# A change to a kernel

A Trainium2 kernel in raw Bass. Each change is traced through the code before it is run; then its result is given, and at the end why.

## The inputs

From the reference program:

~~~python
D_MODEL = 2048
BATCH = 1
SEQ = 256
DEPTH = 2
GRID_W = 64
CTX_LEN = 256
D_MLSTM = D_MODEL // 2
N_MLSTM_HEADS = 4
MLSTM_HEAD_DIM = D_MLSTM // N_MLSTM_HEADS
MLSTM_CHUNK = 64
QK_CONV = 3
N_DIR = 2
D_POOL = D_MODEL - D_MLSTM
POOL_WINDOWS = (2, 4, 8, 16)
N_POOL_GROUPS = len(POOL_WINDOWS)
POOL_GROUP_DIM = D_POOL // N_POOL_GROUPS
N_GATE = 2 * N_DIR * N_MLSTM_HEADS
N_IN_EVEN = 5 * D_MLSTM + N_GATE + 2 * D_POOL
EVEN_SPLITS = (D_MLSTM, 2 * D_MLSTM, 3 * D_MLSTM, 4 * D_MLSTM, 5 * D_MLSTM,
               5 * D_MLSTM + N_GATE, 5 * D_MLSTM + N_GATE + D_POOL)
D_SGU = D_MODEL
N_SGU_HEADS = 8
SGU_HEAD_DIM = D_SGU // N_SGU_HEADS
SGU_CHUNK = 128
N_IN_ODD = 3 * D_SGU
N_EVEN = (DEPTH + 1) // 2
N_ODD = DEPTH // 2
DEEPNORM_ALPHA = (2.0 * DEPTH) ** 0.25
DEEPNORM_BETA = (8.0 * DEPTH) ** -0.25
LN_EPS = 1e-5
DEPTH_2 = 1
N_MEM = 256
RET_HEADS = 8
RET_QK_DIM = 128
RET_V_DIM = 256
D_RET_QK = RET_HEADS * RET_QK_DIM
D_RET_V = RET_HEADS * RET_V_DIM
def setup_inputs(seed=0):
    out = dict(first_inputs(seed))
    for name, value in second_inputs(seed + 1).items():
        if name != "x":
            out[name + "_2"] = value
    return out
def setup_inputs(seed=0):
    import zlib
    import numpy as np
    out = dict(_drawn_inputs(seed))
    spreads = {}
    factors = {'ctx': 5.785,
     'c_ctx': 3.019,
     'ada_b': 4.972,
     'conv_qk': 4.685,
     'b_igate': 200.0,
     'b_fgate': 2.854,
     'mh_norm_g': 8.0,
     'pool_scale': 8.0,
     'sgu_ln_g': 8.0,
     'sgu_ln_b': 8.0,
     'b_sp': 7.042,
     'norm_mix_w_2': 7.474,
     'ret_gn_w_2': 8.0,
     'rnn_conv_b_2': 8.0,
     'rg_b_a_2': 38.954,
     'rg_b_x_2': 29.124,
     'norm_xa_w_2': 8.0,
     'norm_mem_w_2': 8.0,
     'norm_ffn_w_2': 19.94,
     'ffn_conv_b_2': 39.084,
     'final_norm_w_2': 20.14}
    for name, (base, spread) in spreads.items():
        noise = np.random.default_rng([zlib.crc32(name.encode()), seed]).standard_normal(out[name].shape)
        drawn = base * np.exp(spread * noise) if base else spread * noise
        out[name] = __import__('jax').numpy.asarray(drawn.astype(out[name].dtype))
    for name, factor in factors.items():
        out[name] = (out[name] * factor).astype(out[name].dtype)
    return out
~~~

## The kernel

This version passes the check below. Parts that the changes do not touch are left out, as marked.

~~~python
from contextlib import ExitStack
import numpy as np
import concourse.bass as bass
import concourse.mybir as mybir
F32 = mybir.dt.float32
F32R = mybir.dt.float32r
I32 = mybir.dt.int32
ALU = mybir.AluOpType
ACT = mybir.ActivationFunctionType
AX = mybir.AxisListType.X
P = 128
T = 256
D = 2048
DC = D // P
NCOL = 512
KU = 2
UNIT = KU * NCOL
RING = 4
MLSTM_H, MLSTM_D = 4, 256
POOL_G = 4
POOL_WINDOWS = (2, 4, 8, 16)
GRID_W = 64
SGU_H, SGU_CHUNK = 8, 128
RET_H, RET_QK, RET_V = 8, 128, 256
XA_H, XA_D = 4, 512
FF = 5632
# ... lines 27 to 32 stand in the diff
PI_BELOW = 3.1415925
PARAM_COLUMNS = [
# ... lines 35 to 41 stand in the diff
for _name, _n in PARAM_COLUMNS:
    COL[_name] = _at
# ... lines 44 to 74 stand in the diff
    Stage("mlstm_z", "w_mlstm_z", "F", 1, act=2, dve=1, ready=1),
    Stage("pool_z", "w_pool_z", "F", 1, act=2, dve=1, ready=1),
# ... lines 77 to 102 left out
    _s.ready = int(_s.ready)
# ... lines 104 to 107 left out
    ACT_DONE[_s.name], DVE_DONE[_s.name] = _a, _d
STAGE = {_s.name: _s for _s in STAGES}
# ... lines 110 to 116 stand in the diff
    ("ffn_norm", 1, 1, 0), ("ffn_pair", 0, 8, 8), ("final", 1, 1, 1),
]
BEFORE, AFTER = {}, {}
_c = dict(pe=0, act=0, dve=0)
for _name, *_n in SECTIONS:
    BEFORE[_name] = dict(_c)
    _c = {k: _c[k] + n for k, n in zip(("pe", "act", "dve"), _n)}
    AFTER[_name] = dict(_c)
PAIR = dict(mem=8, ctx=16, lat=24, even_out=28, sgu=36, odd_out=40, mix=48, ret_proj=52, rnn_proj=56, mix_out=60,
            xa=68, xa_o=72, ffn=80, ffn_down=91)
class Steps:
    def __init__(self, eng, own, sems):
        self.eng, self.own, self.sems, self.at, self.n = eng, own, sems, 0, 0
    def wait(self, **need):
        for k, n in need.items():
            self.eng.wait_ge(self.sems[k], BEFORE[SECTIONS[self.at][0]][k] + n)
    def done(self, instruction):
        instruction.then_inc(self.sems[self.own], 1)
        self.n += 1
    def end(self, name):
        assert SECTIONS[self.at][0] == name, (name, SECTIONS[self.at])
        before, after = BEFORE[name][self.own], AFTER[name][self.own]
# ... lines 139 to 142 left out
    def __init__(self):
        self.v, self.i, self.step = 0, None, 0
    def add(self, n=1):
# ... lines 146 to 150 left out
    before = [c.v for c, _ in counts]
# ... lines 152 to 161 left out
def build(nc, t):
    ctx = ExitStack()
    with ctx:
# ... lines 165 to 167 left out
        def sb(name, shape, dt=F32):
# ... lines 169 to 173 left out
        w_hi = sb("w_hi", [P, RING, KU, NCOL], F32R)
        w_lo = sb("w_lo", [P, RING, KU, NCOL], F32R)
        a_hi = sb("a_hi", [P, DC, T], F32R)
        a_lo = sb("a_lo", [P, DC, T], F32R)
# ... lines 178 to 180 left out
        def wk(name, shape, offset, dt=F32):
            assert offset + int(np.prod(shape[1:])) * 4 <= 88 * 1024, name
# ... lines 183 to 189 stand in the diff
        cond_silu = wk("cond_silu", [P, DC, 2], 80 * K + 128)
# ... lines 191 to 203 stand in the diff
        qf = wk("qf", [P, 8, T], 40 * K)
        va = wk("va", [P, 2, MLSTM_H, VA], 48 * K)
        h_feat = wk("h_feat", [P, 8, T], 48 * K)
        state_at = 48 * K + 2 * MLSTM_H * VA * 4
        state = wk("state", [P, 8, 2, VA], state_at)
        h_tok_at = state_at + 16 * VA * 4
        h_tok = wk("h_tok", [P, 2, 4 * MLSTM_D], h_tok_at)
        k_tok = wk("k_tok", [P, 2, 4 * MLSTM_D], h_tok_at)
        mask_at = h_tok_at + 8 * K
        mask = wk("mask", [P, 2, 2, T], mask_at)
        pool_mat = wk("pool_mat", [P, POOL_G, P], mask_at + 4 * K)
        pool_tok = wk("pool_tok", [P, 2, 1024], 32 * K)
        pool_feat = wk("pool_feat", [P, 8, T], 40 * K)
        pool_y = wk("pool_y", [P, 8, T], 32 * K)
        pool_w = wk("pool_w", [P, 8, T], state_at)
        sgu_tok = wk("sgu_tok", [P, 2, D], 32 * K)
        sgu_s = wk("sgu_s", [P, DC, T], 48 * K)
        w_sp = wk("w_sp", [P, SGU_H, P], 64 * K)
        b_sp = wk("b_sp", [P, SGU_H, P], 68 * K)
        row_sum = wk("row_sum", [P, SGU_H, P], 72 * K)
# ... lines 224 to 227 left out
        ang_i = wk("ang_i", [P, T], 87 * K, I32)
# ... lines 229 to 243 left out
        prm = sb("prm", [P, N_PARAM])
        ident = sb("ident", [P, P])
        ones = sb("ones", [P, P])
        pick = sb("pick", [4, 4, P])
        mod = sb("mod", [P, 96, 2])
# ... lines 249 to 262 left out
        msc = ctx.enter_context(nc.psum_tensor("msc", [P, 4, NCOL], F32))
        def flat(tile):
            return tile[:].rearrange("p a b -> p (a b)")
        def col(name, c):
            return prm[:, bass.ds(COL[name] + c, 1)]
        def acc_f(g):
            return acc[:, 2 * g:2 * g + 2, :].rearrange("p a b -> p (a b)")
        def sem(name):
            return ctx.enter_context(nc.semaphore(name))
        raw_landed = [sem(f"raw_landed{i}") for i in range(RING)]
        hi_done, lo_done, unit_used = sem("hi_done"), sem("lo_done"), sem("unit_used")
        acc_free, ada_free = sem("acc_free"), sem("ada_free")
# ... lines 275 to 287 stand in the diff
        @block.sync
        def _(sp):
            for q in range(4):
                nc.sync.dma_start(mem[:, 4 * q:4 * q + 4, :], t["mem"][:, 4 * q:4 * q + 4, :]).then_inc(mem_in[q], 16)
            nc.sync.dma_start(prm[:], t["params"]).then_inc(consts_in, 16)
            nc.sync.dma_start(ident[:], t["ident"]).then_inc(consts_in, 16)
            nc.sync.dma_start(ones[:], t["ones"]).then_inc(consts_in, 16)
            nc.sync.dma_start(pick[:], t["pick"]).then_inc(consts_in, 16)
            nc.sync.dma_start(cond[:], t["cond"]).then_inc(cond_in, 16)
# ... lines 297 to 308 stand in the diff
            for stage in STAGES:
                if stage.name == "mem_v":
                    sp.wait_ge(pair_ready, PAIR["mem"])
# ... lines 312 to 318 stand in the diff
                    sp.wait_ge(pe_step, AFTER["mlstm"]["pe"])
                    nc.sync.dma_start(pool_w[:], t["pool_w"]).then_inc(pool_in, 16)
                if stage.name == "sgu_v":
                    sp.wait_ge(pe_step, AFTER["pool"]["pe"])
                    nc.sync.dma_start(w_sp[:], t["w_sp"]).then_inc(sgu_in, 16)
                    nc.sync.dma_start(b_sp[:], t["b_sp"]).then_inc(sgu_in, 16)
                if stage.name == "ret_k":
                    sp.wait_ge(dve_step, AFTER["angles"]["dve"])
                    nc.sync.dma_start(decay[:], t["decay"]).then_inc(ret_in, 16)
                if stage.name == "rnn_x":
                    sp.wait_ge(unit_used, used(STAGE["ret_proj"]))
                    nc.sync.dma_start(rg_w[:], t["rg_w"]).then_inc(rg_in, 16)
                if stage.name == "xa_q":
                    sp.wait_ge(pair_ready, PAIR["mix_out"])
                    sp.wait_ge(kv_stored[0], 16 * 5)
                    sp.wait_ge(kv_stored[1], 16 * 5)
                    nc.sync.dma_start(flat(xa_kf), t["mem_k"]).then_inc(xa_in, 16)
                    nc.sync.dma_start(flat(xa_vt), t["mem_v"]).then_inc(xa_in, 16)
                load(stage)
            sp.wait_ge(dve_step, AFTER["final"]["dve"])
            nc.sync.dma_start(t["out"], y_out[:]).then_inc(y_stored, 16)
            sp.wait_ge(y_stored, 16)
        @block.tensor
        def _(pe):
            steps = Steps(pe, "pe", step_sems)
            pe.sem_inc(unit_used, RING)
            pe.sem_inc(acc_free, 2)
            pe.sem_inc(ada_free, 3)
            def run(name, hi, lo, ready, batch=0, between=None):
                stage = STAGE[name]
# ... lines 349 to 368 stand in the diff
                            between()
                        if first:
                            pe.wait_ge(acc_free, i * 2 + (stage.g0 + g + 1))
                        if batch and g == 0 and KU * k % batch == 0:
                            pe.wait_ge(pair_ready, ready + KU * k // batch + 1)
                        pe.wait_ge(lo_done, i * stage.n + (u + 1 + RING))
                        for c in range(KU):
                            kc = KU * k + c
                            begin, end = first and c == 0, last and c == KU - 1
                            if stage.mode == "F":
                                for m in range(4):
# ... lines 380 to 382 left out
                                    pe.matmul(out, wh, hi[:, kc, :], start=(begin and m % 2 == 0), stop=False,
                                              skip_group_check=True)
                                    pe.matmul(out, wh, lo[:, kc, :], start=False, stop=False,
                                              skip_group_check=True)
# ... lines 387 to 396 left out
                        mm.then_inc(unit_used, 1)
# ... lines 398 to 415 left out
            steps.end("cond")
            steps.end("mem_pair")
# ... lines 418 to 444 stand in the diff
                        mm = pe.transpose(msc[:, 0, 8 * r + 4 * tt:8 * r + 4 * tt + 4],
# ... lines 446 to 490 stand in the diff
                d, h = divmod(r, 4)
                for j in range(2):
                    for kc in range(2):
                        pe.matmul(msc[:, 0, j * T:(j + 1) * T], kf[:, 2 * h + kc, j * P:(j + 1) * P],
                                  qf[:, 2 * h + kc, :], start=(j == 0 and kc == 0), stop=(kc == 1),
                                  skip_group_check=True)
# ... lines 497 to 641 left out
            for h in range(XA_H):
# ... lines 643 to 655 left out
                if h >= 1:
                    pe.wait_ge(pair_ready, PAIR["xa"] + h)
# ... lines 658 to 672 left out
        def walk(stage, i, split, epilogues, last=False):
# ... lines 674 to 681 stand in the diff
                for i in range(stage.iters):
                    yield i, i == stage.iters - 1
# ... lines 684 to 687 left out
        def _(act):
            steps = Steps(act, "act", step_sems)
            done, dve = Count(), Count()
            def split(stage, i, j):
                u = stage.u0 + j
                slot = u % RING
                act.wait_ge(raw_landed[slot], i * (stage.n // RING * 16) + 16 * (u // RING + 1))
                act.wait_ge(unit_used, i * stage.n + (u + 1))
                nc.scalar.copy(w_hi[:, slot], raw[:, slot]).then_inc(hi_done, 1)
# ... lines 697 to 715 stand in the diff
            both = flat(buf_a)
            def to_buffer(func, scale=1.0):
                def group(i, g):
                    nc.scalar.activation(both, acc_f(g), func, scale=scale).then_inc(acc_free, 1)
# ... lines 720 to 722 left out
            def to_slab(slab, func=ACT.Copy, scale=1.0):
                def group(i, g):
                    nc.scalar.activation(flat(slab)[:, bass.ds(i * (8 * T) + g * (4 * T), 4 * T)], acc_f(g), func,
                                         scale=scale).then_inc(acc_free, 1)
# ... lines 727 to 789 left out
            def store(dst, tokens):
                def group(i, g):
# ... lines 792 to 799 left out
                    nc.scalar.dma_start(out, src).then_inc(kv_stored[g], 16)
# ... lines 801 to 815 left out
            def values(i, g):
# ... lines 817 to 819 left out
                mm.then_inc(acc_free, 1)
# ... lines 821 to 850 stand in the diff
            steps.end("lat_gates")
            for r in range(8):
                d, h = divmod(r, 4)
                steps.wait(dve=3 * r + 1)
                for j in range(2):
                    mm = nc.scalar.activation(buf_b[:, j, :], buf_a[:, j, :], ACT.Exp,
                                              bias=columns[:, (4 + d) * 2 + j, h:h + 1])
# ... lines 858 to 1023 left out
        def _(dve):
# ... lines 1025 to 1027 left out
            def split(stage, i, j):
                u = stage.u0 + j
                slot = u % RING
                dve.wait_ge(hi_done, i * stage.n + (u + 1))
                vec.tensor_tensor(w_lo[:, slot], raw[:, slot], w_hi[:, slot].bitcast(F32),
                                  ALU.subtract).then_inc(lo_done, 1)
# ... lines 1034 to 1039 stand in the diff
                    group(i, g)
# ... lines 1041 to 1047 stand in the diff
                def group(i, g):
                    act_at.add(n)
# ... lines 1050 to 1056 left out
            def pair(hi, lo, make, name, before=None):
                def low(q):
                    steps.wait(act=q + 1)
                    vec.tensor_tensor(lo[:, 2 * q:2 * q + 2, :], buf_a[:, 2 * (q % 2):2 * (q % 2) + 2, :],
                                      hi[:, 2 * q:2 * q + 2, :].bitcast(F32), ALU.subtract).then_inc(pair_ready, 1)
# ... lines 1062 to 1081 left out
            def log1p(out, e, t1, t2):
                vec.tensor_scalar(t1, e, 2.0, None, ALU.add)
                dve.drain()
                vec.reciprocal(t1, t1)
                dve.drain()
                vec.tensor_tensor(t1, t1, e, ALU.mult)
                dve.drain()
                vec.tensor_tensor(t2, t1, t1, ALU.mult)
                dve.drain()
                vec.tensor_scalar(out, t2, 1.0 / 17, None, ALU.mult)
                for n in (15, 13, 11, 9, 7, 5, 3):
                    dve.drain()
                    vec.scalar_tensor_tensor(out, out, 1.0 / n, t2, ALU.add, ALU.mult)
                dve.drain()
                vec.scalar_tensor_tensor(out, out, 1.0, t1, ALU.add, ALU.mult)
                dve.drain()
                vec.tensor_scalar(out, out, 2.0, None, ALU.mult)
                dve.drain()
# ... lines 1100 to 1131 left out
            vec.tensor_scalar(lam[:, 1, :], prm[:, COL["rg_b_a"]:COL["rg_b_a"] + 16], 0.5, None, ALU.mult)
            vec.tensor_scalar(lam[:, 2, :], prm[:, COL["rg_b_x"]:COL["rg_b_x"] + 16], 0.5, None, ALU.mult)
# ... lines 1134 to 1152 stand in the diff
            dve.wait_ge(unit_used, used(STAGE["mem_v"]))
            pair(a_hi, a_lo, modulate(ctx_x, 0, 1), "ctx_pair")
# ... lines 1155 to 1161 left out
                        vec.tensor_scalar(dst[:, m, :], src[:, m, :], col(name, c + 2 * n + m), col("ffn_conv_b", c + m),
                                          ALU.mult, ALU.add)
# ... lines 1164 to 1170 left out
            def conv_qk(first):
                def group(i, g):
                    wait_act()
                    ran(conv3(buf_b, buf_a, ("conv_qk", 16), first + 4 * g, True))
# ... lines 1175 to 1196 stand in the diff
                                       ALU.add, ALU.bypass)
                dve.drain()
# ... lines 1199 to 1205 stand in the diff
                dve.drain()
                vec.tensor_scalar(small[:, 0:2], small[:, 0:2], 0.0, None, ALU.max)
                dve.drain()
                for d in range(2):
                    end = T - 1 if d == 0 else 0
                    vec.tensor_tensor(small[:, 2 + d:3 + d], rows[:, 2 + d, end:end + 1], small[:, d:d + 1], ALU.add)
# ... lines 1212 to 1218 stand in the diff
            dve.wait_ge(act_done, ACT_DONE["ctx_v"])
            for r in range(8):
# ... lines 1221 to 1237 stand in the diff
                vec.tensor_tensor_scan(rows[:, 15, ::-1], rows[:, 5, ::-1], rows[:, 5, ::-1], small[:, 3:4], ALU.max, ALU.bypass)
                vec.tensor_copy(rows[:, 12:14, :], rows[:, 4:6, :])
                dve.drain()
                for d in range(2):
                    vec.tensor_scalar(rows[:, 6 + d, :], rows[:, 14 + d, :], small[:, 2 + d:3 + d], -1.0, ALU.subtract, ALU.mult)
                steps.done(vec.scalar_tensor_tensor(rows[:, 0:2, :], rows[:, 2:4, :], -1.0, rows[:, 14:16, :], ALU.mult,
# ... lines 1244 to 1250 stand in the diff
            num = flat(buf_a)
            for r in range(8):
# ... lines 1253 to 1424 left out
            vec.tensor_scalar(ang, pos, col("inv_freq", 0), None, ALU.mult)
# ... lines 1426 to 1564 left out
            def gate_and_value(i, g):
# ... lines 1566 to 1585 left out
                vec.tensor_tensor(flat(h_lo)[:, bass.ds(i * (4 * T), 4 * T)], flat(buf_c),
                                  flat(h_hi)[:, bass.ds(i * (4 * T), 4 * T)].bitcast(F32),
                                  ALU.subtract).then_inc(pair_ready, 1)
# ... lines 1589 to 1592 left out
                mm = vec.scalar_tensor_tensor(y_out[:, c, :], x[:, c, :], col("final_norm", c), rstd[:], ALU.mult, ALU.mult)
            steps.done(mm)
            steps.end("final")
def units(w):
    k, n = w.shape
    w = w.reshape(k // (KU * P), KU, P, n // NCOL, NCOL).transpose(3, 0, 2, 1, 4)
    return np.ascontiguousarray(w).reshape(-1, P, UNIT)
def chunks(a):
# ... lines 1601 to 1606 stand in the diff
    mask = np.where(seen, 0.0, -1e30).astype(np.float32)
    mask = mask.reshape(2, 2, P, T).transpose(2, 0, 1, 3)
    pool = np.zeros((P, POOL_G, P))
    for g, w in enumerate(POOL_WINDOWS):
        for row in range(P // GRID_W):
            for pos in range(GRID_W):
                lo, hi = max(pos - w // 2, 0), min(pos + (w - 1 - w // 2), GRID_W - 1)
# ... lines 1614 to 1623 left out
    return {
        "ident": np.eye(P, dtype=np.float32), "ones": np.ones((P, P), np.float32), "pick": pick,
        "mask": np.ascontiguousarray(mask), "pool_mat": pool.astype(np.float32), "decay": decay.astype(np.float32),
        "inv_freq": np.tile(freq.astype(np.float32), 2),
        "rot_sign": np.repeat(np.float32([-1.0, 1.0]), half),
# ... lines 1629 to 1636 stand in the diff
        "sgu_ln_b": i["sgu_ln_b"], "norm_mix": i["norm_mix_w_2"], "ret_gn": i["ret_gn_w_2"],
# ... lines 1638 to 1646 left out
    assert out["params"].shape == (P, N_PARAM)
# ... lines 1648 to 1663 stand in the diff
    out["w_even_out"] = units(i["w_out_even"][0])
# ... lines 1665 to 1670 left out
    first = 0
# ... lines 1672 to 1692 left out
    t["mem_k"] = nc.dram_tensor("mem_k", (P, DC * T), F32).ap()
    t["mem_v"] = nc.dram_tensor("mem_v", (P, 2 * D), F32).ap()
# ... lines 1695 to 1698 left out
~~~

## The check

Each version is built for the chip and then run in the instruction-level simulator with its race detector on. The run must end, and the outputs must be finite and agree with the reference within bounds. A version can fail by a data race, a semaphore race, a deadlock, NaN or inf, wrong values, a read of memory that it has not written, or a refusal by the build. The simulator fills memory that was never written with NaN and refuses most reads of bytes that still belong to an earlier tile.

## Change 1, to the kernel above

~~~diff
--- before.py
+++ after.py
@@ -27,6 +27,7 @@
 FC = FF // P
 ALPHA = float((2.0 * 2) ** 0.25)
 LN_EPS, GN_EPS, RMS_EPS = 1e-5, 1e-5, 1e-6
+GATE_UNITS = DC * P // UNIT
 VA = MLSTM_D + 1
 ROUND = 1.5 * 2 ** 23
 TWO_PI_PARTS = [6.28125, 0.0019350051879882812, 3.0199159795074593e-07]
@@ -35,7 +36,7 @@
     ("ada_b", 96), ("post_ln_g", 32), ("post_ln_b", 32), ("conv_qk", 48), ("mh_norm_g", 8), ("pool_scale", 8),
     ("sgu_ln_g", 16), ("sgu_ln_b", 16), ("norm_mix", 16), ("ret_gn", 16), ("rnn_conv_w", 64), ("rnn_conv_b", 16),
     ("rg_b_a", 16), ("rg_b_x", 16), ("rg_lambda", 16), ("norm_xa", 16), ("norm_mem", 16), ("norm_ffn", 16),
-    ("ffn_conv_w", 3 * 2 * FC), ("ffn_conv_b", 2 * FC), ("final_norm", 16), ("gate_bias", 16), ("inv_freq", 1), ("rot_sign", 1),
+    ("ffn_conv_w", 3 * 2 * FC), ("ffn_conv_b", 2 * FC), ("final_norm", 16), ("gate_bias", 1), ("inv_freq", 1), ("rot_sign", 1),
 ]
 COL = {}
 _at = 0
@@ -44,31 +45,30 @@
     _at += _n
 N_PARAM = _at
 class Stage:
-    def __init__(self, name, weights, mode, iters, group_units=DC // KU, first=0, ada=None, act=1, dve=0, ready=0):
-        self.name, self.weights, self.mode, self.iters, self.first = name, weights, mode, iters, first
-        self.group_units, self.ada = group_units, ada
+    def __init__(self, name, weights, mode, iters, group_units=DC // KU, ada=None, gate=False, act=1, dve=0, ready=0):
+        self.name, self.weights, self.mode, self.iters = name, weights, mode, iters
+        self.group_units, self.ada, self.gate = group_units, ada, gate
         self.act, self.dve, self.ready = act * 2, dve * 2, ready * 2
-        if ada is None:
-            self.kinds = [("w", g, k) for g in range(2) for k in range(group_units)]
-        else:
-            self.kinds = []
-            w = a = 0
-            for u in range(4 * 2 * group_units):
-                if u % 4 == 0:
-                    self.kinds.append(("w", w // group_units, w % group_units))
-                    w += 1
-                else:
-                    self.kinds.append(("a", a // group_units, a % group_units))
-                    a += 1
+        self.n_w = 2 * group_units
+        self.kinds = [("w", *divmod(n, group_units), (n + 1) % group_units == 0) for n in range(self.n_w)]
+        if ada is not None:
+            mixed = []
+            for n in range(self.n_w // 2):
+                a = [("a", *divmod(3 * n + m, DC // KU), (3 * n + m + 1) % (DC // KU) == 0) for m in range(3)]
+                mixed += [self.kinds[2 * n], a[0], self.kinds[2 * n + 1], a[1], a[2]]
+            self.kinds = mixed
+        if gate:
+            self.kinds += [("x", 0, k, k == GATE_UNITS - 1) for k in range(GATE_UNITS)]
         self.n = len(self.kinds)
         self.total = self.n * iters
+        assert iters == 1 or self.n % RING == 0
 STAGES = [
-    Stage("mem_k", "w_mem", "F", 2, ada=0, act=1),
-    Stage("mem_v", "w_mem", "T", 2, ada=12, act=1, first=128),
-    Stage("ctx_k", "w_k", "F", 1, act=2, dve=1),
-    Stage("ctx_v", "w_v", "T", 1, act=1),
-    Stage("lat_k", "w_k", "F", 1, act=2, dve=1),
-    Stage("lat_v", "w_v", "T", 1, act=1),
+    Stage("mem_k", "w_xa_k", "F", 2, ada=0),
+    Stage("mem_v", "w_xa_v", "T", 2, ada=6),
+    Stage("ctx_k", "w_k", "F", 1, ada=12, gate=True, act=2, dve=1),
+    Stage("ctx_v", "w_v", "T", 1, ada=15),
+    Stage("lat_k", "w_k", "F", 1, ada=18, gate=True, act=2, dve=1),
+    Stage("lat_v", "w_v", "T", 1, ada=21),
     Stage("lat_q", "w_q", "F", 1, act=2, dve=1),
     Stage("lat_o", "w_o", "T", 1, act=1, dve=1),
     Stage("pool_u", "w_pool_u", "T", 1, act=1),
@@ -110,7 +110,7 @@
 LAST = STAGES[-1]
 SECTIONS = [
     ("mem_norm", 1, 5, 4), ("cond", 0, 2, 2), ("mem_pair", 0, 8, 8), ("lam", 0, 1, 1), ("mod", 1, 0, 1),
-    ("ctx_pair", 0, 8, 8), ("ctx_gates", 13, 13, 12), ("lat_pair", 0, 8, 8), ("lat_gates", 3, 2, 4),
+    ("ctx_pair", 0, 8, 8), ("ctx_gates", 11, 12, 10), ("lat_pair", 0, 8, 8), ("lat_gates", 1, 2, 3),
     ("mlstm", 16, 8, 24), ("mh_norm", 2, 3, 2), ("pool", 4, 4, 0), ("ln0", 1, 1, 1), ("sgu_pair", 0, 8, 8),
     ("sgu_mix", 5, 2, 6), ("ln1", 1, 1, 1), ("mix_norm", 1, 5, 8), ("mix_pair", 0, 8, 8), ("angles", 0, 1, 2), ("retention", 20, 13, 10),
     ("rglru", 16, 36, 16), ("xa_norm", 1, 1, 0), ("xa_pair", 0, 8, 8), ("attention", 12, 12, 8),
@@ -183,7 +183,7 @@
             return place(name, shape, dt, work + offset)
         K = 1024
         mem = wk("mem", [P, DC, T], 0)
-        mod_rows = wk("mod_rows", [4, 96 * P], 16 * K)
+        mod_rows = wk("mod_rows", [4, 48 * P], 16 * K)
         cond_pair = wk("cond_pair", [P, DC, P], 64 * K, F32R)
         kv_stage = wk("kv_stage", [P, 2, 2 * NCOL], 72 * K)
         cond = wk("cond", [P, DC, 2], 80 * K)
@@ -191,13 +191,10 @@
         square = wk("square", [P, DC, T], 32 * K)
         ctx_x = wk("ctx_x", [P, DC, T], 0)
         rows = wk("rows", [4, 16, T], 0)
-        gate_w = wk("gate_w", [P, DC, 16], 16 * K)
-        gate_hi = wk("gate_hi", [P, DC, 16], 17 * K, F32R)
-        gate_lo = wk("gate_lo", [P, DC, 16], 18 * K, F32R)
-        gates = wk("gates", [P, 2, 16], 19 * K)
-        columns = wk("columns", [P, 16, 4], 19 * K + 128)
-        small = wk("small", [4, 4], 19 * K + 512)
-        gate_tmp = wk("gate_tmp", [P, 4, 2, 8], 20 * K)
+        mod_rows2 = wk("mod_rows2", [4, 2, 3 * NCOL], 18 * K)
+        gate_tmp = wk("gate_tmp", [P, 5, T], 40 * K)
+        columns = wk("columns", [P, 16, 4], 16 * K)
+        small = wk("small", [4, 4], 17 * K)
         b_hi = wk("b_hi", [P, DC, T], 0, F32R)
         b_lo = wk("b_lo", [P, DC, T], 16 * K, F32R)
         kf = wk("kf", [P, 8, T], 32 * K)
@@ -275,13 +272,14 @@
         act_done, dve_done, pair_ready = sem("act_done"), sem("dve_done"), sem("pair_ready")
         consts_in, x_in, cond_in = sem("consts_in"), sem("x_in"), sem("cond_in")
         mem_in = [sem(f"mem_in{q}") for q in range(4)]
-        ctx_in, gate_in, pool_in, sgu_in = sem("ctx_in"), sem("gate_in"), sem("pool_in"), sem("sgu_in")
+        ctx_in, pool_in, sgu_in = sem("ctx_in"), sem("pool_in"), sem("sgu_in")
         ret_in, rg_in, xa_in, mask_in = sem("ret_in"), sem("rg_in"), sem("xa_in"), sem("mask_in")
         kv_stored = [sem("kv_stored0"), sem("kv_stored1")]
         y_stored = sem("y_stored")
         pe_step, act_step, dve_step = sem("pe_step"), sem("act_step"), sem("dve_step")
         step_sems = dict(pe=pe_step, act=act_step, dve=dve_step)
         eps_set = sem("eps_set")
+        rows_turned = sem("rows_turned")
         block = ctx.enter_context(nc.Block())
         def used(stage):
             return RING + stage.u0 + stage.total
@@ -297,12 +295,16 @@
             nc.sync.dma_start(x[:], t["x"]).then_inc(x_in, 16)
             nc.sync.dma_start(ang_i[:], t["positions"].partition_broadcast(P)).then_inc(ret_in, 16)
             def load(stage):
-                src = t[stage.weights]
                 for i in rounds(sp, stage.iters):
-                    for j in range(stage.n):
+                    for j, (kind, g, k, _) in enumerate(stage.kinds):
                         u = stage.u0 + j
                         sp.wait_ge(lo_done, i * stage.n + (u + 1))
-                        at_ = i * stage.n + (stage.first + j)
+                        if kind == "w":
+                            src, at_ = t[stage.weights], i * stage.n_w + (g * stage.group_units + k)
+                        elif kind == "a":
+                            src, at_ = t["w_ada"], i * (3 * DC // KU) + ((stage.ada + g) * (DC // KU) + k)
+                        else:
+                            src, at_ = t["w_gate"], k
                         nc.sync.dma_start(raw[:, u % RING].rearrange("p a b -> p (a b)"),
                                           src[bass.ds(at_, 1), :, :].rearrange("a p n -> p (a n)")
                                           ).then_inc(raw_landed[u % RING], 16)
@@ -312,7 +314,6 @@
                     nc.sync.dma_start(ctx_x[:], t["ctx"]).then_inc(ctx_in, 16)
                 if stage.name == "ctx_v":
                     sp.wait_ge(pair_ready, PAIR["ctx"])
-                    nc.sync.dma_start(gate_w[:], t["gate_w"]).then_inc(gate_in, 16)
                     nc.sync.dma_start(mask[:], t["mask"]).then_inc(mask_in, 16)
                     nc.sync.dma_start(pool_mat[:], t["pool_mat"]).then_inc(mask_in, 16)
                 if stage.name == "pool_u":
@@ -349,20 +350,34 @@
                 for i in rounds(pe, stage.iters):
                     if not batch:
                         pe.wait_ge(pair_ready, ready)
-                    for j, (kind, g, k) in enumerate(stage.kinds):
+                    for j, (kind, g, k, ends) in enumerate(stage.kinds):
                         u = stage.u0 + j
                         slot = u % RING
-                        first, last = k == 0, k == stage.group_units - 1
+                        first, last = k == 0, ends
                         if kind == "a":
                             if first:
-                                pe.wait_ge(ada_free, i * 6 + (stage.ada + g + 1))
+                                pe.wait_ge(ada_free, i * 3 + (stage.ada + g + 1))
                             pe.wait_ge(lo_done, i * stage.n + (u + 1 + RING))
                             for c in range(KU):
                                 kc = KU * k + c
-                                pe.matmul(msc[:, g % 3, :], cond_pair[:, kc, :], w_hi[:, slot, c, :],
+                                pe.matmul(msc[:, g, :], cond_pair[:, kc, :], w_hi[:, slot, c, :],
                                           start=(first and c == 0), stop=False)
-                                mm = pe.matmul(msc[:, g % 3, :], cond_pair[:, kc, :], w_lo[:, slot, c, :],
+                                mm = pe.matmul(msc[:, g, :], cond_pair[:, kc, :], w_lo[:, slot, c, :],
                                                start=False, stop=(last and c == KU - 1))
+                            mm.then_inc(unit_used, 1)
+                            continue
+                        if kind == "x":
+                            if first:
+                                pe.wait_ge(ada_free, stage.ada + 3 + 3)
+                            pe.wait_ge(lo_done, u + 1 + RING)
+                            w_h = w_hi[:, slot].rearrange("p a b -> p (a b)")
+                            w_l = w_lo[:, slot].rearrange("p a b -> p (a b)")
+                            for c in range(UNIT // P):
+                                kc = UNIT // P * k + c
+                                cols = slice(c * P, (c + 1) * P)
+                                pe.matmul(msc[:, 2, 0:T], w_h[:, cols], hi[:, kc, :], start=(kc == 0), stop=False)
+                                pe.matmul(msc[:, 2, 0:T], w_h[:, cols], lo[:, kc, :], start=False, stop=False)
+                                mm = pe.matmul(msc[:, 2, 0:T], w_l[:, cols], hi[:, kc, :], start=False, stop=(kc == DC - 1))
                             mm.then_inc(unit_used, 1)
                             continue
                         if first and g == 1 and between:
@@ -418,27 +433,18 @@
             steps.end("lam")
             run("mem_k", a_hi, a_lo, 0, batch=2)
             run("mem_v", a_hi, a_lo, PAIR["mem"])
-            pe.wait_ge(ada_free, 3 + 24)
-            for c in range(96):
+            pe.wait_ge(ada_free, 3 + 12)
+            for c in range(48):
                 mm = pe.transpose(msc[:, 3, 4 * c:4 * c + 4], mod_rows[:, c * P:(c + 1) * P], ident[0:4, 0:4])
             steps.done(mm)
             steps.end("mod")
             steps.end("ctx_pair")
-            def gate_logits():
-                for tt in range(2):
-                    for kc in range(DC):
-                        for n, (a, w) in enumerate(((a_hi, gate_hi), (a_lo, gate_hi), (a_hi, gate_lo))):
-                            mm = pe.matmul(msc[:, 0, 16 * tt:16 * tt + 16], a[:, kc, tt * P:(tt + 1) * P],
-                                           w[:, kc, :], start=(kc == 0 and n == 0 and tt == 0),
-                                           stop=(kc == DC - 1 and n == 2), skip_group_check=True)
-                steps.done(mm)
-            def gate_rows():
-                for kind in range(4):
-                    for tt in range(2):
-                        at_ = (kind % 2) * T + tt * P
-                        mm = pe.transpose(msc[0:4, 1 + kind // 2, at_:at_ + P],
-                                          gates[:, tt, 4 * kind:4 * kind + 4], ident[:])
-                steps.done(mm)
+            def turn_rows(n):
+                pe.wait_ge(ada_free, 3 + 12 + 3 * (n + 1))
+                for c in range(12):
+                    at_ = 4 * (48 + 12 * n + c)
+                    mm = pe.transpose(msc[:, 3, at_:at_ + 4], mod_rows2[:, n % 2, c * P:(c + 1) * P], ident[0:4, 0:4])
+                mm.then_inc(rows_turned, 1)
             def row_columns(first, n):
                 for r in range(n):
                     for tt in range(2):
@@ -446,45 +452,44 @@
                                           rows[:, first + r, tt * P:(tt + 1) * P], ident[0:4, 0:4])
                 steps.done(mm)
             run("ctx_k", a_hi, a_lo, PAIR["mem"], batch=2)
-            steps.wait(dve=1)
-            gate_logits()
-            def ctx_gate_rows():
-                steps.wait(dve=3)
-                gate_rows()
-            run("ctx_v", a_hi, a_lo, PAIR["ctx"], between=ctx_gate_rows)
+            def in_ctx_v():
+                steps.wait(dve=1)
+                turn_rows(0)
+            run("ctx_v", a_hi, a_lo, PAIR["ctx"], between=in_ctx_v)
             pe.wait_ge(act_done, ACT_DONE["ctx_v"])
             for tt in range(2):
                 for c in range(8):
                     mm = pe.transpose(acc[:, 2 * tt + c // 4, (c % 4) * P:(c % 4 + 1) * P],
                                       kf[:, c, tt * P:(tt + 1) * P], ident[:])
                 steps.done(mm)
-            steps.wait(act=5)
+            turn_rows(1)
+            steps.wait(act=4)
             row_columns(8, 2)
             for r in range(8):
                 h = r % 4
                 buf = flat(buf_b) if r % 2 == 0 else flat(buf_c)
-                steps.wait(dve=5 + r)
+                steps.wait(dve=3 + r)
                 if r >= 2:
-                    steps.wait(act=6 + r - 2)
+                    steps.wait(act=5 + r - 2)
                 for kc in range(2):
                     for tt in range(2):
                         mm = pe.matmul(acc[:, 2 * (r % 2) + kc, 0:VA],
                                        k_tok[:, tt, h * MLSTM_D + kc * P:h * MLSTM_D + (kc + 1) * P],
                                        buf[:, tt * VA:(tt + 1) * VA], start=(tt == 0), stop=(tt == 1))
                 steps.done(mm)
-            steps.wait(act=13)
+            steps.wait(act=12)
             steps.end("ctx_gates")
             steps.end("lat_pair")
             run("lat_k", a_hi, a_lo, PAIR["ctx"], batch=2)
-            gate_logits()
-            def lat_gate_rows():
-                steps.wait(dve=2)
-                gate_rows()
-            run("lat_v", a_hi, a_lo, PAIR["lat"], between=lat_gate_rows)
+            def in_lat_v():
+                steps.wait(dve=1)
+                turn_rows(2)
+            run("lat_v", a_hi, a_lo, PAIR["lat"], between=in_lat_v)
             run("lat_q", a_hi, a_lo, PAIR["lat"])
-            steps.wait(act=2, dve=3)
+            turn_rows(3)
+            steps.wait(act=2, dve=2)
             row_columns(8, 6)
-            steps.wait(dve=4)
+            steps.wait(dve=3)
             steps.end("lat_gates")
             pe.wait_ge(act_done, ACT_DONE["lat_q"])
             for r in range(8):
@@ -674,8 +679,8 @@
             for j in range(stage.n):
                 if not (last and j + RING >= stage.n):
                     split(stage, i, j + RING)
-                kind, g, k = stage.kinds[j]
-                if k == stage.group_units - 1:
+                kind, g, _, ends = stage.kinds[j]
+                if ends:
                     epilogues[kind](i, g, i * stage.n + (stage.u0 + j + 1 + RING))
         def stage_rounds(eng, stage, *counts):
             if stage is LAST:
@@ -697,19 +702,27 @@
             def ran(instruction):
                 instruction.then_inc(act_done, 1)
                 done.add()
+            def forget_exp(i, g, n_used):
+                steps.wait(dve=1)
+                steps.done(nc.scalar.activation(gate_tmp[64:P, 2, :], gate_tmp[64:P, 1, :], ACT.Exp, scale=-1.0))
             def run(name, group):
                 stage = STAGE[name]
                 def rows_out(i, g, n_used):
+                    if stage.ada >= 18 and g == 0:
+                        act.wait_ge(rows_turned, stage.ada // 3 - 5)
                     act.wait_ge(unit_used, n_used)
-                    at_ = i * (6 * NCOL) + (stage.ada + g) * NCOL
-                    nc.scalar.copy(mod_rows[:, bass.ds(at_, NCOL)], msc[0:4, g % 3, :]).then_inc(ada_free, 1)
+                    if stage.ada < 12:
+                        out = mod_rows[:, bass.ds(i * (3 * NCOL) + (stage.ada + g) * NCOL, NCOL)]
+                    else:
+                        out = mod_rows2[:, stage.ada // 3 % 2, g * NCOL:(g + 1) * NCOL]
+                    nc.scalar.copy(out, msc[0:4, g, :]).then_inc(ada_free, 1)
                 def finish(i, g, n_used):
                     act.wait_ge(unit_used, n_used)
                     if dve.v:
                         act.wait_ge(dve_done, dve.at())
                     group(i, g)
                 for i, last in stage_rounds(act, stage, (done, stage.act), (dve, stage.dve)):
-                    walk(stage, i, split, {"w": finish, "a": rows_out}, last)
+                    walk(stage, i, split, {"w": finish, "a": rows_out, "x": forget_exp}, last)
             def out_and_free(out, g, func=ACT.Copy, scale=1.0, width=None):
                 src = acc_f(g) if width is None else acc[:, 2 * g:2 * g + 2, :]
                 return nc.scalar.activation(out, src, func, scale=scale)
@@ -821,30 +834,23 @@
                 act.drain()
                 ran(act.nop())
             run("ctx_k", conv_silu(kf))
-            act.wait_ge(gate_in, 16)
-            steps.done(nc.scalar.copy(gate_hi[:], gate_w[:]))
-            def forget_exp(n):
-                steps.wait(dve=n)
-                steps.done(nc.scalar.activation(gate_tmp[:, 1], gate_tmp[:, 0], ACT.Exp, scale=-1.0))
-            forget_exp(2)
             run("ctx_v", values)
             act.wait_ge(kv_stored[0], 16 * 5)
             act.wait_ge(kv_stored[1], 16 * 5)
             for tt in range(2):
-                steps.wait(pe=3 + tt)
+                steps.wait(pe=1 + tt)
                 steps.done(nc.scalar.copy(k_tok[:, tt, :], acc_f(tt)))
-            steps.wait(dve=4)
+            steps.wait(dve=2)
             steps.done(nc.scalar.activation(rows[:, 8:10, :], rows[:, 6:8, :], ACT.Exp))
             for r in range(8):
-                steps.wait(pe=6 + r)
+                steps.wait(pe=4 + r)
                 steps.done(nc.scalar.activation(state[:, r, :, :], acc[:, 2 * (r % 2):2 * (r % 2) + 2, 0:VA], ACT.Copy,
                                                 scale=MLSTM_D ** -0.5))
             steps.end("ctx_gates")
             pair(a_hi, "lat_pair")
             run("lat_k", conv_silu(kf))
-            forget_exp(1)
             run("lat_v", values)
-            steps.wait(dve=3)
+            steps.wait(dve=2)
             nc.scalar.activation(rows[:, 8:10, :], rows[:, 6:8, :], ACT.Exp)
             steps.done(nc.scalar.activation(rows[:, 10:12, :], rows[:, 0:2, :], ACT.Exp))
             run("lat_q", conv_silu(qf))
@@ -1034,6 +1040,16 @@
             def ran(instruction):
                 instruction.then_inc(dve_done, 1)
                 done.add()
+            def gates_out(i, g, n_used):
+                dve.wait_ge(unit_used, n_used)
+                vec.tensor_scalar(gate_tmp[:, 0, :], msc[:, 2, 0:T], col("gate_bias", 0), None, ALU.add)
+                dve.drain()
+                z = gate_tmp[64:P, 0, :]
+                steps.done(vec.scalar_tensor_tensor(gate_tmp[64:P, 1, :], z, -1.0, z, ALU.mult, ALU.max))
+                steps.wait(act=1)
+                log1p(gate_tmp[64:P, 3, :], gate_tmp[64:P, 2, :], gate_tmp[64:P, 1, :], gate_tmp[64:P, 4, :])
+                vec.scalar_tensor_tensor(z, z, 0.0, gate_tmp[64:P, 3, :], ALU.min, ALU.subtract)
+                dve.drain()
             def run(name, group, between=None):
                 stage = STAGE[name]
                 def finish(i, g, n_used):
@@ -1041,7 +1057,7 @@
                     if g == 0 and between:
                         between()
                 for i, last in stage_rounds(dve, stage, (done, stage.dve), (act_at, stage.act)):
-                    walk(stage, i, split, {"w": finish, "a": lambda i, g, n: None}, last)
+                    walk(stage, i, split, {"w": finish, "a": lambda i, g, n: None, "x": gates_out}, last)
             def wait_act(n=1):
                 dve.wait_ge(act_done, act_at.add(n))
             def none(n=1):
@@ -1134,19 +1150,21 @@
             steps.end("lam")
             run("mem_k", none())
             run("mem_v", none())
+            def make_mod(layer):
+                part = mod[:, 48 * layer:48 * layer + 48, :]
+                rows4 = msc[:, 3, 192 * layer:192 * layer + 192].rearrange("p (c n) -> p c n", n=4)
+                vec.tensor_copy(part, rows4[:, :, 0:4:2])
+                dve.drain()
+                vec.tensor_tensor(part, part, rows4[:, :, 1:4:2], ALU.add)
+                dve.drain()
+                bias = prm[:, COL["ada_b"] + 48 * layer:COL["ada_b"] + 48 * layer + 48]
+                vec.tensor_tensor(part, part, bias.unsqueeze(2).to_broadcast([P, 48, 2]), ALU.add)
+                dve.drain()
+                scale = mod[:, 48 * layer + 16:48 * layer + 32, :]
+                vec.tensor_scalar(scale, scale, 1.0, None, ALU.add)
+                dve.drain()
             steps.wait(pe=1)
-            rows4 = msc[:, 3, 0:384].rearrange("p (c n) -> p c n", n=4)
-            vec.tensor_copy(mod[:], rows4[:, :, 0:4:2])
-            dve.drain()
-            vec.tensor_tensor(mod[:], mod[:], rows4[:, :, 1:4:2], ALU.add)
-            dve.drain()
-            vec.tensor_tensor(mod[:], mod[:], prm[:, COL["ada_b"]:COL["ada_b"] + 96].unsqueeze(2).to_broadcast([P, 96, 2]),
-                              ALU.add)
-            dve.drain()
-            for layer in range(2):
-                scale = mod[:, 48 * layer + 16:48 * layer + 32, :]
-                mm = vec.tensor_scalar(scale, scale, 1.0, None, ALU.add)
-            dve.drain()
+            make_mod(0)
             steps.done(dve.drain())
             steps.end("mod")
             dve.wait_ge(ctx_in, 16)
@@ -1175,22 +1193,10 @@
                     act_at.add()
                 return group
             run("ctx_k", conv_qk(8))
-            steps.wait(act=1)
-            steps.done(vec.tensor_tensor(gate_lo[:], gate_w[:], gate_hi[:].bitcast(F32), ALU.subtract))
-            def gates_out(n_act):
-                steps.wait(pe=1)
-                bias = prm[:, COL["gate_bias"]:COL["gate_bias"] + 16].unsqueeze(1).to_broadcast([P, 2, 16])
-                vec.tensor_tensor(gates[:], msc[:, 0, 0:32].rearrange("p (a b) -> p a b", a=2), bias, ALU.add)
-                dve.drain()
-                z = gates[:, :, 8:16]
-                steps.done(vec.scalar_tensor_tensor(gate_tmp[:, 0], z, -1.0, z, ALU.mult, ALU.max))
-                steps.wait(act=n_act)
-                log1p(gate_tmp[:, 2], gate_tmp[:, 1], gate_tmp[:, 0], gate_tmp[:, 3])
-                steps.done(vec.scalar_tensor_tensor(z, z, 0.0, gate_tmp[:, 2], ALU.min, ALU.subtract))
             def decays():
-                steps.wait(pe=2)
-                vec.tensor_copy(rows[:, 0:2, :].rearrange("p a b -> p (a b)"), msc[0:4, 1, :])
-                vec.tensor_copy(log_f, msc[0:4, 2, :])
+                for d in range(2):
+                    vec.tensor_copy(rows[:, d, :], gate_tmp[32 * d:32 * d + 4, 0, :])
+                    vec.tensor_copy(rows[:, 12 + d, :], gate_tmp[64 + 32 * d:68 + 32 * d, 0, :])
                 dve.drain()
                 vec.tensor_tensor_scan(rows[:, 2, :], log_f[:, 0:T], log_f[:, 0:T], 0.0, ALU.add, ALU.bypass)
                 vec.tensor_tensor_scan(rows[:, 3, ::-1], log_f[:, T:2 * T][:, ::-1], log_f[:, T:2 * T][:, ::-1], 0.0,
@@ -1199,7 +1205,6 @@
                 vec.tensor_tensor(rows[:, 4:6, :], rows[:, 0:2, :], rows[:, 2:4, :], ALU.subtract)
                 dve.drain()
             log_f = rows[:, 12:14, :].rearrange("p a b -> p (a b)")
-            gates_out(2)
             def ctx_rows():
                 decays()
                 vec.tensor_reduce(small[:, 0:2], rows[:, 4:6, :], AX, ALU.max)
@@ -1212,7 +1217,7 @@
                     mm = vec.tensor_scalar(rows[:, 6 + d, :], rows[:, 4 + d, :], small[:, d:d + 1], None, ALU.subtract)
                 steps.done(mm)
             run("ctx_v", none(), between=ctx_rows)
-            steps.wait(pe=5)
+            steps.wait(pe=3)
             vec.tensor_copy(columns[:, 0:4, :].rearrange("p a b -> p (a b)"), msc[:, 0, 0:16])
             vec.memset(va[:, :, :, MLSTM_D:VA], 1.0)
             dve.drain()
@@ -1221,17 +1226,16 @@
                 d, h = divmod(r, 4)
                 buf = flat(buf_b) if r % 2 == 0 else flat(buf_c)
                 if r >= 2:
-                    steps.wait(pe=6 + r - 2)
+                    steps.wait(pe=4 + r - 2)
                 for tt in range(2):
                     mm = vec.tensor_scalar(buf[:, tt * VA:(tt + 1) * VA], va[:, tt, h, :], columns[:, 2 * d + tt, h:h + 1],
                                            None, ALU.mult)
                 steps.done(mm)
             steps.end("ctx_gates")
             dve.wait_ge(x_in, 16)
-            dve.wait_ge(pe_step, BEFORE["ctx_gates"]["pe"] + 1)
+            dve.wait_ge(unit_used, used(STAGE["ctx_v"]))
             pair(a_hi, a_lo, modulate(x, 0, 0), "lat_pair")
             run("lat_k", conv_qk(8))
-            gates_out(1)
             def lat_rows():
                 decays()
                 vec.tensor_tensor_scan(rows[:, 14, :], rows[:, 4, :], rows[:, 4, :], small[:, 2:3], ALU.max, ALU.bypass)
@@ -1244,7 +1248,9 @@
                                                     ALU.subtract))
             run("lat_v", none(), between=lat_rows)
             run("lat_q", conv_qk(0))
-            steps.wait(pe=3)
+            dve.wait_ge(rows_turned, 4)
+            make_mod(1)
+            steps.wait(pe=1)
             steps.done(vec.tensor_copy(columns[:, 0:12, :].rearrange("p a b -> p (a b)"), msc[:, 0, 0:48]))
             steps.end("lat_gates")
             dve.wait_ge(mask_in, 32)
@@ -1601,6 +1607,10 @@
     return np.ascontiguousarray(a.reshape(a.shape[0], -1, P).transpose(2, 1, 0))
 def columns_of(v):
     return v.reshape(-1, P).T
+def spread_heads(a):
+    out = np.zeros((a.shape[0], 4, 32), a.dtype)
+    out[:, :, :4] = a.reshape(a.shape[0], 4, 4)
+    return out.reshape(a.shape[0], P)
 def constants():
     s, q = np.arange(T)[:, None], np.arange(T)[None, :]
     seen = np.stack([s <= q, s >= q])
@@ -1629,8 +1639,7 @@
     }
 def lay_out(i):
     const = constants()
-    bias = np.concatenate([i["b_igate"][0].reshape(1, -1), i["b_fgate"][0].reshape(1, -1)], axis=1)
-    bias = np.broadcast_to(bias, (P, 16))
+    bias = spread_heads(np.concatenate([i["b_igate"][0].reshape(1, -1), i["b_fgate"][0].reshape(1, -1)], axis=1)).T
     parts = {
         "ada_b": i["ada_b"], "post_ln_g": i["post_ln_g"], "post_ln_b": i["post_ln_b"], "conv_qk": i["conv_qk"],
         "mh_norm_g": i["mh_norm_g"], "pool_scale": i["pool_scale"], "sgu_ln_g": i["sgu_ln_g"],
@@ -1648,16 +1657,14 @@
     out["x"], out["ctx"], out["mem"] = chunks(i["x"][0]), chunks(i["ctx"][0]), chunks(i["mem_2"][0])
     out["cond"] = np.ascontiguousarray(np.stack([i["c"][0].reshape(DC, P).T, i["c_ctx"].reshape(DC, P).T], axis=2))
     out["positions"] = np.ascontiguousarray(i["positions_2"].reshape(T))
-    kv = np.concatenate([units(i["xa_w_k_2"][0]), units(i["xa_w_v_2"][0])])
-    ada = np.concatenate([units(i["ada_w"][0]), units(i["ada_w"][1])])
-    n = len(kv)
-    out["w_mem"] = np.concatenate([kv[:, None], ada.reshape(n, 3, P, UNIT)], axis=1).reshape(4 * n, P, UNIT)
+    out["w_xa_k"], out["w_xa_v"] = units(i["xa_w_k_2"][0]), units(i["xa_w_v_2"][0])
+    out["w_ada"] = np.concatenate([units(i["ada_w"][0]), units(i["ada_w"][1])])
     w = i["w_in_even"][0]
     n_m = MLSTM_H * MLSTM_D
     for k, name in enumerate(("w_q", "w_k", "w_v", "w_o", "w_mlstm_z")):
         out[name] = units(w[:, k * n_m:(k + 1) * n_m])
-    gate = w[:, 5 * n_m:5 * n_m + 16]
-    out["gate_w"] = np.ascontiguousarray(gate.reshape(DC, P, 16).transpose(1, 0, 2))
+    gate = spread_heads(w[:, 5 * n_m:5 * n_m + 16])
+    out["w_gate"] = np.ascontiguousarray(gate.reshape(GATE_UNITS, UNIT // P, P, P).transpose(0, 2, 1, 3)).reshape(-1, P, UNIT)
     out["w_pool_u"] = units(w[:, 5 * n_m + 16:6 * n_m + 16])
     out["w_pool_z"] = units(w[:, 6 * n_m + 16:])
     out["pool_w"] = np.ascontiguousarray(i["pool_w"][0].reshape(POOL_G, 2, P, 256).transpose(2, 0, 1, 3)).reshape(P, 8, 256)
~~~

### Trace

1. The diff, in order.
- Constants and params: `GATE_UNITS` is 2; `gate_bias` shrinks to 1 column.
- `Stage`: kinds become 4-tuples "w"/"a"/"x". The ada work spreads over six stages, and ctx_k and lat_k gain gate units.
- `SECTIONS`: ctx_gates becomes (11,12,10), lat_gates (1,2,3).
- Layout: `mod_rows` is halved, `mod_rows2` is new at 18K, `gate_tmp` moves to 40K, and `columns` and `small` move. `cond_pair` stays at 64K.
- Semaphores: `gate_in` goes, `rows_turned` comes.
- SP `load` picks one of three sources; the gate_w load goes.
- PE: "a" uses `msc[:, g]`, "x" uses bank 2, `turn_rows` uses bank 3; waits are renumbered.
- ACT: `forget_exp` and `rows_out` change.
- DVE: `gates_out`, `make_mod`, `decays`; the lat_pair wait moves.
- Host: `spread_heads`, `w_gate`, `w_ada`.

2. Do the unit counts hold? n_w = 16. The mixed list has 8 trips of 2 "w" and 3 "a": 16 + 24 = 40 units, and "a" groups 0..2 have 8 units each. Two iterations in mem_k and mem_v need 40 % 4 = 0, which holds. ctx_k and lat_k have 42 units and one trip, so the assertion passes. Ada groups are mem_k 0-5, mem_v 6-11, ctx_k 12-14, ctx_v 15-17, lat_k 18-20, lat_v 21-23: 24 groups of 512 columns, all of both layers. Counts agree.

3. Do the step counts match `SECTIONS`? In ctx_gates PE does 2 + 1 + 8 = 11. ACT does forget 1, k_tok 2, exp 1, state 8 = 12. DVE does gates 1, rows 1, scaled buffers 8 = 10. In lat_gates PE does 1, ACT 1 + 1, DVE 1 + 1 + 1. Every `steps.wait` index fits these, for example `steps.wait(pe=4 + r)` after PE's three earlier steps. No missing increment here.

4. Can bank 2 collide between "x" and "a"? In ctx_k "x" waits `ada_free` >= 12 + 6 = 18, which is 3 + 12 + 3, so ACT has emptied group 2. In ctx_v group 2 waits only for 18, already met, while DVE may still read the gate logits. But "a" group 2 begins at index 16, in trip n = 5, and "w" group 1 begins at trip n = 4, where `in_ctx_v` runs `steps.wait(dve=1)`. That step is issued after the read of `msc[:, 2, 0:T]` and a drain. lat_v has the same wait. Ordered.

5. Bank 0: `row_columns(8, 2)` follows `turn_rows(1)`, whose `ada_free` wait covers ctx_v's row copies. DVE's `columns` copy precedes the `dve=3 + r` waits, hence precedes lat_k's "a" group 0. Bank 3 holds 192 columns per layer: `turn_rows(0)` starts at 4*48 = 192 and `turn_rows(3)` ends at 384. Layer 0 has been read by `make_mod(0)` before ctx_pair. Closed.

6. `mod_rows2`: slot `ada // 3 % 2` is 0 for ada 12, 1 for 15, 0 for 18, 1 for 21, matching `n % 2`. Reuse waits `rows_turned` >= 1 and >= 2, both met by turns on PE before the writes are needed. Its bytes 18K-30K overlap `mod_rows` (16K-40K), but ctx_k's row copies wait for units PE runs after the 48 transposes. No cycle appears: turn 0 needs only ctx_k's copies.

7. Gate operands: `spread_heads` puts the four kinds at partitions 0, 32, 64, 96, and `decays` copies 4 rows from each into partitions 0-3, with starts at quadrant boundaries. Padding weights and biases are zero, so Exp and log1p stay finite. `gate_tmp` occupies 40K-45K. `qf` is at 40K-48K and is first written in lat_q, after `lat_rows` has read the gates. `kf` ends at 40K. Closed.

8. Who holds `cond_pair`'s bytes when each "a" matmul reads them? It is `wk("cond_pair", [P, DC, P], 64 * K, F32R)`: 16*128*4 = 8192 bytes, 65536 to 73728. Before the change its readers were in mem_k and mem_v. Now ctx_k, ctx_v, lat_k and lat_v read it too, through `pe.matmul(msc[:, g, :], cond_pair[:, kc, :], ...)`.
`state_at` = 49152 + 2*4*257*4 = 49152 + 8224 = 57376. `state` is 8*2*257*4 = 16448 bytes, 57376 to 73824. Each r takes 2056 bytes: r = 0 is 57376-59432, r = 3 is 63544-65600, r = 4 is 65600-67656, r = 7 is 71768-73824. So r = 3..7 cover all of `cond_pair`.

9. Do the state writes precede later readers? ACT runs `nc.scalar.activation(state[:, r, :, :], ...)` for eight r after ctx_v. PE then runs `steps.wait(act=12)` before `steps.end("ctx_gates")` and only afterwards `run("lat_k", ...)`. So on every schedule all of `cond_pair` has been replaced by mLSTM state before the lat_k and lat_v "a" units. ctx_v's units come earlier: state writes wait for PE steps after ctx_v, so ada 12-17 are intact. Does any printed line rebuild `cond_pair` between? `steps.end("cond")` precedes mem_k, and the printed lat sections have no such write; lines left out around the ACT pair do not name one either as far as printed.

10. What kind of failure is it? The overwrite and the read are ordered by `act_step`, so no race. The bytes are written and finite, so no NaN, and `state` itself is left whole. Both views are manual placements in one work area, so the bytes read are simply the state's values. Rows 0-3 of the product are state values times ada weights in place of the conditioning. These give chunks 72-95: the upper half of layer 1's scale (layer chunks 24-31) and all of its gate (32-47). `make_mod(1)` puts them in `mod`, and the SGU layer uses it, so the output differs grossly.

11. Weighing: banks, slots, counts and gate rows close. The overlap of `state` with `cond_pair` is certain and ordered, so it shows as finite, wrong modulation for layer 1. A refusal as a read of another tile's bytes is the lesser possibility. The forecast is wrong values.

Verdict before the run: it gives wrong values (chance of passing: 5 in 100).

### Result

The version read memory that it had not written, or went out of bounds.

~~~text
RuntimeError: Attempt to read data for sbuf tensor cond_pair_57 (id: 14) accessed memory that's potentially conflicting with
  - state_74 (line 167, 
~~~

## Trying a fix

Steps 8 and 9 found it: `cond_pair_57` is `cond_pair`, and `state_74` is `state`, whose bytes cover it before the lat stages read it. The message is cut after line 167. Repair needs 8 KiB untouched through lat_v; 24K-32K qualifies once `mod_rows`, `mod_rows2` and `gate_tmp` move.

~~~diff
--- before.py
+++ after.py
@@ -184,6 +184,6 @@
         K = 1024
         mem = wk("mem", [P, DC, T], 0)
-        mod_rows = wk("mod_rows", [4, 48 * P], 16 * K)
-        cond_pair = wk("cond_pair", [P, DC, P], 64 * K, F32R)
+        mod_rows = wk("mod_rows", [4, 48 * P], 40 * K)
+        cond_pair = wk("cond_pair", [P, DC, P], 24 * K, F32R)
         kv_stage = wk("kv_stage", [P, 2, 2 * NCOL], 72 * K)
         cond = wk("cond", [P, DC, 2], 80 * K)
@@ -192,6 +192,6 @@
         ctx_x = wk("ctx_x", [P, DC, T], 0)
         rows = wk("rows", [4, 16, T], 0)
-        mod_rows2 = wk("mod_rows2", [4, 2, 3 * NCOL], 18 * K)
-        gate_tmp = wk("gate_tmp", [P, 5, T], 40 * K)
+        mod_rows2 = [wk("mod_rows2_0", [4, 3 * NCOL], 40 * K), wk("mod_rows2_1", [4, 3 * NCOL], 18 * K)]
+        gate_tmp = wk("gate_tmp", [P, 5, T], 4 * K)
         columns = wk("columns", [P, 16, 4], 16 * K)
         small = wk("small", [4, 4], 17 * K)
@@ -444,5 +444,5 @@
                 for c in range(12):
                     at_ = 4 * (48 + 12 * n + c)
-                    mm = pe.transpose(msc[:, 3, at_:at_ + 4], mod_rows2[:, n % 2, c * P:(c + 1) * P], ident[0:4, 0:4])
+                    mm = pe.transpose(msc[:, 3, at_:at_ + 4], mod_rows2[n % 2][:, c * P:(c + 1) * P], ident[0:4, 0:4])
                 mm.then_inc(rows_turned, 1)
             def row_columns(first, n):
@@ -715,5 +715,5 @@
                         out = mod_rows[:, bass.ds(i * (3 * NCOL) + (stage.ada + g) * NCOL, NCOL)]
                     else:
-                        out = mod_rows2[:, stage.ada // 3 % 2, g * NCOL:(g + 1) * NCOL]
+                        out = mod_rows2[stage.ada // 3 % 2][:, g * NCOL:(g + 1) * NCOL]
                     nc.scalar.copy(out, msc[0:4, g, :]).then_inc(ada_free, 1)
                 def finish(i, g, n_used):
~~~

`cond_pair` then shares no byte with `state`. `mod_rows` ends at 64K and is turned before `va` is written. Slot 0 at 40K is turned inside lat_v, before `qf`; slot 1 ends at 24K. `gate_tmp` shares rows 4 to 8, which `decays` overwrites only after copying and a drain. The risks are an unprinted user of 24K-32K and a second fault hidden so far; both look moderate, so passing is likely. Chance of passing: 77 in 100.

The patched version passed the check.

The passing run confirms that `cond_pair` at 24K-32K stays intact through `lat_v`; the patched version was not run on a chip. The patch cures the fault, adds no wait and gives up only the single `mod_rows2` tile. The forecast says rows 4 to 8, "which `decays` overwrites"; `decays` rewrites only rows 4 and 5 there, and later lines rewrite 6 to 8. `gate_tmp` moves to clear slot 0 at 40K.

## Why change 1 failed

The rule is the check's own: most reads of bytes that still belong to an earlier tile are refused, this matmul's among them. Both placements stood in the kernel before the change. What protected them was order: only `mem_k` and `mem_v` held ada units, ahead of the state writes.

A chip would be harmed by the code's own order: state values would enter the modulation of layer 1 (not run).

The trace in hindsight. Steps 8 and 9 decide the case and hold. Step 10 went wrong. It says "Both views are manual placements in one work area, so the bytes read are simply the state's values", and step 11 calls a refusal "the lesser possibility". That assumed without checking that the simulator tracks nothing for hand-placed tensors. The check printed with the kernel says that it "refuses most reads of bytes that still belong to an earlier tile", and the two names come from separate `wk` calls. The refusal comes at the read, before any output can be compared, so the run ends there and not with wrong values.

Wrong modulation, as step 10 describes it, is what follows where nothing stops the read. The trace named no second fault, and the patched version's pass showed none.

To carry over. When a change gives a hand-placed buffer later readers, add up in bytes every tile written over its range up to the last new read. Under a checker that tracks tile ownership, placements may overlap, but most reads of bytes that another tile has since written are refused even when they are ordered, before outputs are compared.
